# A change to a kernel

A Trainium2 kernel in raw Bass. Each change is traced through the code before it is run; then its result is given, and at the end why.

## The inputs

From the reference program:

~~~python
D_MODEL = 1024
BATCH = 1
SEQ = 256
DEPTH = 2
DEC_BATCH = 8
DEC_SEQ = 4
PAST_LEN = 256
PAGE_SIZE = 128
HEAD_DIM = 64
H_A = 8
H_B = 8
KV_B = 2
G_B = H_B // KV_B
H_IDX = 8
D_IDX = 64
MOBA_BLOCK = 256
MOBA_TOPK = 3
DSA_TOPK = 256
NUM_BUCKETS = 32
MAX_DISTANCE = 128
D_CONV = D_MODEL
CONV_W = 3
N_GROUPS = 4
EXPERTS_PER_GROUP = 8
N_EXPERTS = N_GROUPS * EXPERTS_PER_GROUP
EXPERT_TOPK = 2
D_EXPERT = D_MODEL // 2
EXPERT_ROWS = 128
MOBA_Q_CHUNK = 32
DSA_Q_CHUNK = 128
LN_EPS = 1e-5
N_ATTN_LAYERS = (DEPTH + 1) // 2
N_CONV_LAYERS = DEPTH // 2
ATTN_COLS = (H_A * HEAD_DIM, H_A * HEAD_DIM, H_A * HEAD_DIM,
             H_B * HEAD_DIM, KV_B * HEAD_DIM, KV_B * HEAD_DIM,
             H_IDX * D_IDX, D_IDX, H_IDX)
ATTN_SPLITS = tuple(int(s) for s in np.cumsum(ATTN_COLS)[:-1])
ATTN_IN = sum(ATTN_COLS)
ATTN_OUT = (H_A + H_B) * HEAD_DIM
kernel_name = 'hybrid_moba_dsa_shortconv_hmoe_step'
F32 = jnp.float32
~~~

The reference program's inputs, by name, type and shape:

~~~text
x_prompt: float32 [1, 256, 1024]
x_sample: float32 [8, 4, 1024]
cache_k_a: float32 [1, 20, 128, 8, 64]
cache_v_a: float32 [1, 20, 128, 8, 64]
cache_k_b: float32 [1, 20, 128, 2, 64]
cache_v_b: float32 [1, 20, 128, 2, 64]
cache_k_idx: float32 [1, 20, 128, 64]
state_conv: float32 [1, 8, 2, 1024]
page_table: int32 [8, 2]
rel_bias: float32 [32, 16]
w_attn_in: float32 [1, 1024, 2888]
w_attn_out: float32 [1, 1024, 1024]
w_conv_in: float32 [1, 1024, 3072]
conv_w: float32 [1, 3, 1024]
w_conv_out: float32 [1, 1024, 1024]
w_router_group: float32 [2, 1024, 4]
b_router_group: float32 [2, 4]
w_router_expert: float32 [2, 1024, 32]
b_router_expert: float32 [2, 32]
w_exp_gate: float32 [2, 32, 1024, 512]
w_exp_up: float32 [2, 32, 1024, 512]
w_exp_down: float32 [2, 32, 512, 1024]
ln_g: float32 [2, 2, 1024]
ln_b: float32 [2, 2, 1024]
~~~

## The kernel

This version passes the check below. Parts that the changes do not touch are left out, as marked.

~~~python
import math
from contextlib import ExitStack
import numpy as np
import concourse.bass as bass
from concourse import mybir
F32 = mybir.dt.float32
I32 = mybir.dt.int32
U32 = mybir.dt.uint32
ALU = mybir.AluOpType
ACT = mybir.ActivationFunctionType
AX = mybir.AxisListType
D = 1024
DC = D // 128
SEQ = 256
DEC_B, DEC_T = 8, 4
NS = DEC_B * DEC_T
NTOK = SEQ + NS
TILES = [(0, 128), (128, 128), (256, NS)]
DEPTH = 2
ALPHA = (2 * DEPTH) ** 0.25
EPS = 1e-5
PAST, PAGE = 256, 128
N_PAGES = PAST // PAGE
NK_S = PAST + DEC_T
HD, HA, HB, KVB, HI = 64, 8, 8, 2, 8
HEADS = HA + HB
# ... lines 27 to 32 left out
QK_SCALE = 1.0 / math.sqrt(HD)
NEG, TAKEN = -1e30, -3e38
ATTN_IN = 2888
NE, NG, EPG, FE = 32, 4, 8, 512
FC = FE // 128
CAP = 64
PASSES = -(-NTOK // CAP)
SLOTS = PASSES * NE * CAP
DIST0 = PAST + DEC_T - 1
TABLE_W = 388
# ... lines 43 to 63 left out
        tok = (4 * g + b) * DEC_T + q
# ... lines 65 to 85 left out
def build_in(nc, t, ctx, stage):
    def sem(name):
        return ctx.enter_context(nc.semaphore(name))
    TOTAL = 53200
    mem = ctx.enter_context(nc.sbuf_tensor("mem", [128, TOTAL], F32))
    def region(lo, hi):
        at = [lo]
        def take(*dims):
            n = int(np.prod(dims))
            a = mem[:, at[0]:at[0] + n]
            at[0] += n + n % 2
            assert at[0] <= hi, (lo, hi, at[0])
            names = "abcd"[:len(dims)]
            if len(dims) > 1:
                sizes = {x: d for x, d in zip(names[:-1], dims)}
                a = a.rearrange("p (" + " ".join(names) + ") -> p " + " ".join(names), **sizes)
            return a
        return take
    SLOT = 3 * DC * FE
    S0 = TOTAL - 3 * SLOT
    WORK = 9350
    common = region(0, WORK)
    CST = common(C_STAY)
    X = common(3, D)
    XT = common(DC, NTOK)
# ... lines 111 to 121 stand in the diff
    slots = [mem[:, S0 + k * SLOT:S0 + (k + 1) * SLOT] for k in range(3)]
    WG = [s[:, 0:4096].rearrange("p (c f) -> p c f", c=DC) for s in slots]
    WU = [s[:, 4096:8192].rearrange("p (c f) -> p c f", c=DC) for s in slots]
    WD = [s[:, 8192:12288].rearrange("p (c n) -> p c n", c=FC) for s in slots]
    slot0 = region(S0, S0 + SLOT)
# ... lines 127 to 141 stand in the diff
    MX, SUM, RIN = work(32), work(32), work(32)
    SMX, SSUM, SRIN, MX8, WVT, WV, WM, PGT, PN = work(4), work(4), work(4), work(8), work(8), work(2), work(2, 32), work(16), work(4, 32)
# ... lines 144 to 152 stand in the diff
    ZT, UB, HSB, CB, SCW, SCT, UL = cv(DC, NTOK), cv(2, SEQ + 2 + DEC_B * 6), cv(2, NTOK), cv(2, NTOK), cv(D), cv(DC, 19), cv(DC, 18)
    bank = [ctx.enter_context(nc.psum_tensor(f"bank{i}", [128, 512], F32)) for i in range(8)]
    table_d = nc.dram_tensor("bias_table", [128, 17, TABLE_W], F32).ap()
    xrows_d = [nc.dram_tensor(f"x_rows{i}", [NTOK, D], F32).ap() for i in range(DEPTH)]
    slot_tok_d = [nc.dram_tensor(f"slot_token{i}", [SLOTS, 1], I32).ap() for i in range(DEPTH)]
    yslot_d = [nc.dram_tensor(f"slot_out{i}", [NE * CAP, D], F32).ap() for i in range(DEPTH)]
    ymore_d = [nc.dram_tensor(f"slot_more{i}", [SLOTS - NE * CAP, D], F32).ap() for i in range(DEPTH)]
    ld_const, ld_x, ld_small, ld_rb, ld_ln, ld_pt, ld_wout = (sem("ld_" + n) for n in ("const", "x", "small", "rb", "ln", "pt", "wout"))
    ld_win = [sem(f"ld_win{k}") for k in range(3)]
    st_rows, st_out, st_state, st_tab, ld_bias, ld_state, ld_wco = (sem(n) for n in ("st_rows", "st_out", "st_state", "st_tab", "ld_bias", "ld_state", "ld_wco"))
    act_own, dve_own, pool_own = sem("act_own"), sem("dve_own"), sem("pool_own")
    rb_zero, rb_set, tab_psum, tab_sb = (sem(n) for n in ("rb_zero", "rb_set", "tab_psum", "tab_sb"))
    xT_psum, xT_evac, proj_psum, proj_evac = (sem(n) for n in ("xT_psum", "xT_evac", "proj_psum", "proj_evac"))
    ktok_psum, ktok_evac = sem("ktok_psum"), sem("ktok_evac")
    idx_psum, idx_relu, idx_acc, sel_ready, comb_ready = (sem(n) for n in ("idx_psum", "idx_relu", "idx_acc", "sel_ready", "comb_ready"))
# ... lines 168 to 174 stand in the diff
    smp_scored, smp_exp, smp_p, smp_T, smp_Tevac, smp_O, smp_y = (
        sem("smp_" + n) for n in ("scored", "exp", "p", "T", "Tevac", "O", "y"))
    op_psum, op_added, ln_stat, ln_rstd, ln_done = (sem(n) for n in ("op_psum", "op_added", "ln_stat", "ln_rstd", "ln_done"))
    ro_psum, ro_top, ro_exp, ro_hot, ro_rank, ro_slot = (sem("ro_" + n) for n in ("psum", "top", "exp", "hot", "rank", "slot"))
    st_x, zero_set, st_zero, scattered, ld_tok, tok_f, tok_T, tok_idx = (
        sem(n) for n in ("st_x", "zero_set", "st_zero", "scattered", "ld_tok", "tok_f", "tok_T", "tok_idx"))
# ... lines 181 to 196 stand in the diff
            n[0] += 1
            ins.then_inc(own, 1)
            eng.wait_ge(own, n[0])
        return link
    def wait(eng, s, value):
        if isinstance(value, int) and value <= 0:
            return
# ... lines 204 to 213 stand in the diff
    block = ctx.enter_context(nc.Block())
    @block.sync
    def _(sp):
# ... lines 217 to 221 left out
        for k, (lo, n) in enumerate(W_BLOCKS):
# ... lines 223 to 243 left out
        k_caches = [(t["cache_k_a"].rearrange(pages), 0, 512), (t["cache_k_b"].rearrange(pages), 512, 128),
                    (t["cache_k_idx"].rearrange("l p t d -> (l p) t d"), 640, 64)]
# ... lines 246 to 263 stand in the diff
            sp.dma_start(WU[k], t["w_exp_up"][layer, e].rearrange("(p c) f -> p c f", c=DC)).then_inc(ld_wu[k], 16)
            if free is not None:
                wait(sp, dn_psum, free)
            sp.dma_start(WD[k], t["w_exp_down"][layer, e].rearrange("(c p) n -> p c n", p=128)).then_inc(ld_wd[k], 16)
        def experts(layer):
            base = NE * layer
            sp.wait_ge(ln_done, 6 * layer + 3)
# ... lines 271 to 276 stand in the diff
                for u in range(6):
                    load_expert(layer, i, u, base + number(i, u) - 2)
            for u in range(NE % 6):
# ... lines 280 to 287 stand in the diff
                        sp.dma_start(WG[0], t["w_exp_gate"][layer, e].rearrange("(p c) f -> p c f", c=DC)).then_inc(s["w"], 16)
                        sp.dma_start(WU[0], t["w_exp_up"][layer, e].rearrange("(p c) f -> p c f", c=DC)).then_inc(s["w"], 16)
                        sp.dma_start(WD[0], t["w_exp_down"][layer, e].rearrange("(c p) n -> p c n", p=128)).then_inc(s["w"], 16)
                sp.wait_ge(s["dn"], n_more)
# ... lines 292 to 320 stand in the diff
        sp.dma_start(t["y_sample"].rearrange("b t d -> (b t) d"), X[0:NS, 2, :]).then_inc(st_out, 16)
        sp.wait_ge(st_out, 32)
# ... lines 323 to 329 stand in the diff
            pool.dma_start(slot_tok_d[layer].rearrange("(p n) o -> p (n o)", p=128), ZERO.bitcast(I32)).then_inc(st_zero, 16)
        pool.wait_ge(proj_evac, len(PROJ))
        for u in range(2 * HB):
            h, qt = HA + u // 2, u % 2
            n = 128 * (qt + 1)
# ... lines 335 to 342 stand in the diff
            wait(pool, smp_S, b - 1)
            nc.gpsimd.tensor_copy(KTB[b % 2][:, 0:4, PAST:NK_S], QKVT[:, KA:KA + 4, lo:lo + DEC_T])
# ... lines 345 to 353 left out
        def experts(layer):
# ... lines 355 to 360 left out
            for i, (_, n) in enumerate(TILES):
                for k in range(2):
                    pool.indirect_dma_start(
# ... lines 364 to 391 stand in the diff
                        n = (r - 1) * NE + e
                        pool.wait_ge(s["T"], n)
                        pool.dma_start(IDXC[0:CAP, 0:1].bitcast(I32), slot_tok_d[layer][bass.ds((r * NE + e) * CAP, CAP)]).then_inc(s["tok"], 16)
                        pool.wait_ge(s["tok"], 16 * (n + 1))
# ... lines 396 to 402 stand in the diff
            for k in range(2):
                pool.wait_ge(st_y[k], 16 * (NE // 2) * (layer + 1))
# ... lines 405 to 431 left out
    def _(act):
        link = linker(act, act_own)
        def copy(out, in_):
            return nc.scalar.copy(out, in_)
        def silu(out, in_):
            return nc.scalar.activation(out, in_, ACT.Silu)
# ... lines 438 to 440 left out
        for i in range(DEPTH):
            act.dma_start(WR[:, i, :, 0:NG], t["w_router_group"][i].rearrange("(c p) n -> p c n", p=128)).then_inc(ld_small, 16)
# ... lines 443 to 468 stand in the diff
                rows = TILES[tile][1]
                copy(V[0:rows, tile, col:col + n], src[0:rows, 0:n]).then_inc(proj_evac, 1)
# ... lines 471 to 479 left out
        for i in range(2 * HI):
# ... lines 481 to 483 left out
            nc.scalar.activation(RELU[:, i % 2, 0:n], bank[i % 2][:, 0:n], ACT.Relu).then_inc(idx_relu, 1)
# ... lines 485 to 500 stand in the diff
                copy(YT[:, u // 4, 0:SEQ], bank[4 + (u // 4) % 2][:, 0:SEQ]).then_inc(att_Oevac, 1)
# ... lines 502 to 535 left out
        def experts(layer):
            base = NE * layer
            for i in range(3):
                act.wait_ge(ro_top, 2 * (3 * layer + i) + 1)
                nc.scalar.activation(L8[0:TILES[i][1], 0:NG], L8[0:TILES[i][1], 0:NG], ACT.Exp, bias=GT[0:TILES[i][1], 0:1],
                                     accum_out=GSUM[0:TILES[i][1], i:i + 1]).then_inc(ro_exp, 1)
# ... lines 542 to 573 stand in the diff
                act.wait_ge(st_y[k], 16 * (NE // 2) * (layer + 1))
            with act.If(full > 0):
                with act.Fori(1, PASSES) as r:
# ... lines 577 to 591 stand in the diff
        evac_xT(1)
# ... lines 593 to 611 left out
    def _(dve):
        link = linker(dve, dve_own)
        V_ = nc.vector
# ... lines 615 to 638 left out
        for qt in range(2):
# ... lines 640 to 644 left out
        def score(u):
# ... lines 646 to 669 stand in the diff
        V_.memset(QAS, 0.0)
# ... lines 671 to 732 left out
        def route(layer):
# ... lines 734 to 776 left out
            link(V_.tensor_reduce(GT[0:1, 3:4], bank[7][0:1, 96:128], AX.X, ALU.max))
# ... lines 778 to 794 stand in the diff
                for u in range(6):
# ... lines 796 to 800 left out
            with dve.If(full > 0):
                with dve.Fori(1, PASSES) as r:
# ... lines 803 to 810 stand in the diff
            for i, (_, n) in enumerate(TILES):
                x, y0, y1 = X[0:n, i, :], YG[0:n, 0, :], YG[0:n, 1, :]
                done = 6 * layer + 2 * i
# ... lines 814 to 855 left out
    @block.tensor
# ... lines 857 to 863 stand in the diff
        def transpose_x(k):
# ... lines 865 to 873 left out
        for g, (load, lo, n, chunk, tile, _) in enumerate(PROJ):
# ... lines 875 to 906 left out
        def scores(u):
            h, qt = u // 2, u % 2
            n, p = 128 * (qt + 1), 64 * (h % 2)
            if h < HA:
                q, k = QA + h // 2, KA + h // 2
# ... lines 912 to 925 stand in the diff
            pe.wait_ge(att_Tevac, u + 1)
# ... lines 927 to 929 left out
            out = bank[4 + (h // 2) % 2][64 * (h % 2):64 * (h % 2) + 64, 128 * qt:128 * qt + 128]
# ... lines 931 to 940 stand in the diff
        values(2 * HEADS - 1)
# ... lines 942 to 980 left out
        for j in range(4):
# ... lines 982 to 984 left out
            tr(bank[j][0:NS, 256:384], PN[:, j, :], 128).then_inc(smp_T, 1)
# ... lines 986 to 996 stand in the diff
                for odd in range(2):
# ... lines 998 to 1004 stand in the diff
            last.then_inc(smp_O, 1)
# ... lines 1006 to 1014 left out
        def route(layer):
# ... lines 1016 to 1028 left out
                mm(bank[7][0:n, 32 * i:32 * i + 32], TRI[0:n, 0:n], HOT[0:n, i, :], start=i == 0, stop=True).then_inc(ro_rank, 1)
            for i, (_, n) in enumerate(TILES):
# ... lines 1031 to 1084 stand in the diff
            with pe.If(full > 0):
                with pe.Fori(1, PASSES) as r:
                    with pe.Fori(0, NE) as e:
# ... lines 1088 to 1100 stand in the diff
        pe.wait_ge(smp_y, 1)
# ... lines 1102 to 1161 left out
~~~

## The check

Each version is built for the chip and then run in the instruction-level simulator with its race detector on. The run must end, and the outputs must be finite and agree with the reference within bounds. A version can fail by a data race, a semaphore race, a deadlock, NaN or inf, wrong values, a read of memory that it has not written, or a refusal by the build. The simulator fills memory that was never written with NaN and refuses most reads of bytes that still belong to an earlier tile.

## Change 1, to the kernel above

~~~diff
--- before.py
+++ after.py
@@ -111,11 +111,11 @@
     LNP = common(2, D)
     WR = common(DEPTH, DC, NG + NE)
     RBI = common(DEPTH, NG + NE)
-    SLOTI, SLOTM, TOKI, IDXI, IDXC, FLAG = common(6), common(6), common(3), common(NE), common(2), common(2)
+    SLOTI, SLOTM, TOKI, IDXI, IDXC, FLAG = common(6), common(6), common(3), common(NE // 2), common(4), common(2)
     ZERO = common(SLOTS // 128)
     NEGH, L8, GT, GATE, EF, RK, QQ, SLOTF = common(1), common(8), common(6), common(6), common(6), common(6), common(6), common(6)
     TOP8, GIX, EIX, GSUM, RR, DEN = common(8), common(8), common(8), common(3), common(3), common(3)
-    HOT, HOTK, LG, PEN, RANKT, TKI, TKF = common(3, NE), common(6, NE), common(NG + NE), common(NG), common(NE), common(CAP), common(CAP)
+    HOT, HOTK, LG, PEN, RANKT, TKI, TKF = common(3, NE), common(6, NE), common(NG + NE), common(NG), common(NE), common(2 * CAP), common(2 * CAP)
     STATS, MV, VE, RSTD = common(12), common(3, 2), common(3), common(3)
     ID, TRI, ONE = CST[:, C_ID:C_ID + 128], CST[:, C_TRI:C_TRI + 128], CST[:, C_ONE:C_ONE + 128]
     IOTA = CST[:, C_IOTA:C_IOTA + NE]
@@ -127,15 +127,19 @@
     WOUT, V, KTOK = slot0(DC, D), slot0(3, 648), slot0(3, 704)
     att = region(S0 + SLOT, TOTAL)
     WIN = [att(DC, 512) for _ in range(3)]
-    QKVT, YT, BM = att(19, NTOK), att(DC, NTOK), att(17, 256)
+    att_rest = region(S0 + 2 * SLOT, TOTAL)
+    QKVT, BM = att_rest(19, NTOK), att_rest(17, 256)
+    PB, COMB = att_rest(5, 256), att_rest(4, 256)
+    YT = XT
     sample = region(S0 + SLOT, S0 + SLOT + 3 * 4096)
     KRAW = [sample(N_PAGES, 704) for _ in range(2)]
+    VRAW = [None, None, *(a[:, :, 0:640] for a in KRAW)]
     KTB = [sample(6, NK_S) for _ in range(2)]
-    VRAW = [sample(N_PAGES, 640) for _ in range(2)]
+    VRAW[0:2] = [sample(N_PAGES, 640) for _ in range(2)]
     QAS, QBS, QIS, PT = sample(4, DEC_B, 32), sample(DEC_B, 32), sample(DEC_B, 32), sample(4, 3, 128)
     RIS = [sample(NK_S) for _ in range(2)]
     work = region(WORK, S0)
-    PB, PTB, COMB, SELM, ACC, RELU = work(3, 256), work(2, 2, 128), work(2, 256), work(2, 256), work(2, 256), work(2, 256)
+    PTB, SELM, ACC, RELU = work(2, 2, 128), work(2, 256), work(2, 256), work(2, 256)
     SBIAS, SMASK, PS4, SCS = work(2, NK_S), work(NK_S), work(4, NK_S), work(NK_S + PADS_S)
     AC = work(C_END - C_STAY)
     TAB, RB = work(TABLE_W), work(17)
@@ -144,9 +148,11 @@
     REP, PAT, HM, NEW, OH = (AC[:, a - C_STAY:b - C_STAY] for a, b in (
         (C_REP, C_PAT), (C_PAT, C_HM), (C_HM, C_NEW), (C_NEW, C_OH), (C_OH, C_END)))
     moe = region(WORK, S0)
-    XG, XGT, SG, HT, YO = moe(2, D), moe(2, DC, CAP), moe(2, FC, CAP), moe(2, FC, CAP), moe(2, D)
+    XG, HID, HT, YO = moe(3, D), moe(2, FE), moe(2, FC, CAP), moe(2, D // 2)
+    XT2 = XT.rearrange("p c n -> p (c n)")
+    XGT = [a.rearrange("p (c n) -> p c n", c=DC) for a in (XT2[:, 0:DC * 2 * CAP], XT2[:, DC * 2 * CAP:2 * DC * 2 * CAP], moe(DC * 2 * CAP))]
     YG = region(WORK, S0)(2, D)
-    WC = [slots[1 + k // 3][:, 4096 * (k % 3):4096 * (k % 3 + 1)].rearrange("p (c n) -> p c n", c=DC) for k in range(6)]
+    WC = [slots[2 - 2 * (k // 3)][:, 4096 * (k % 3):4096 * (k % 3 + 1)].rearrange("p (c n) -> p c n", c=DC) for k in range(6)]
     WCO = region(S0 + SLOT, TOTAL)(DC, D)
     ULT = region(S0 + SLOT + 8192, TOTAL)(D)
     cv = region(WORK, S0)
@@ -168,7 +174,7 @@
     att_S, att_scored, att_exp, att_p, att_T, att_Tevac, att_O, att_Oevac = (
         sem("att_" + n) for n in ("S", "scored", "exp", "p", "T", "Tevac", "O", "Oevac"))
     ld_k = [sem(f"ld_k{k}") for k in range(2)]
-    ld_v = [sem(f"ld_v{k}") for k in range(2)]
+    ld_v = [sem(f"ld_v{k}") for k in range(4)]
     kt_psum, kt_evac, k_new, q_zero, q_cut, smp_S, smp_Sevac, smp_relu = (
         sem(n) for n in ("kt_psum", "kt_evac", "k_new", "q_zero", "q_cut", "smp_S", "smp_Sevac", "smp_relu"))
     w_psum, w_mat, sc_psum, sc_mask, rep_psum = (sem(n) for n in ("w_psum", "w_mat", "sc_psum", "sc_mask", "rep_psum"))
@@ -181,16 +187,16 @@
     ld_wg = [sem(f"ld_wg{k}") for k in range(3)]
     ld_wu = [sem(f"ld_wu{k}") for k in range(3)]
     ld_wd = [sem(f"ld_wd{k}") for k in range(3)]
-    gath = [sem(f"gath{k}") for k in range(2)]
-    idx_cur, xg_T, xg_evac, gu_psum, silu_done, h_done, dn_psum, y_evac = (
-        sem(n) for n in ("idx_cur", "xg_T", "xg_evac", "gu_psum", "silu_done", "h_done", "dn_psum", "y_evac"))
+    gath = [sem(f"gath{k}") for k in range(3)]
+    idx_cur, xg_zero, xg_T, xg_evac, gu_psum, silu_done, h_done, ht_T, ht_evac, dn_psum, y_evac = (
+        sem(n) for n in ("idx_cur", "xg_zero", "xg_T", "xg_evac", "gu_psum", "silu_done", "h_done", "ht_T", "ht_evac", "dn_psum", "y_evac"))
     st_y = [sem(f"st_y{k}") for k in range(2)]
     ygath = [sem(f"ygath{k}") for k in range(2)]
     y_used, pe_passed, pool_passed = sem("y_used"), sem("pe_passed"), sem("pool_passed")
     ld_wc = [sem(f"ld_wc{k}") for k in range(2)]
     cv_in_T, cv_in, cv_psum, cv_h, cv_u, cv_z, cv_lT, cv_lsb = (
         sem("cv_" + n) for n in ("in_T", "in", "psum", "h", "u", "z", "lT", "lsb"))
-    more = [{n: sem(f"more{i}_{n}") for n in ("w", "tok", "gath", "T", "Tevac", "gu", "silu", "h", "dn", "y", "st", "more")} for i in range(DEPTH)]
+    more = [{n: sem(f"more{i}_{n}") for n in ("w", "tok", "gath", "T", "Tevac", "gu", "silu", "h", "hT", "hTe", "dn", "y", "st", "more")} for i in range(DEPTH)]
     def linker(eng, own):
         n = [0]
         def link(ins):
@@ -204,10 +210,19 @@
         eng.wait_ge(s, value)
     def number(i, u):
         return 6 * i + u
+    ORDER = [(2, 1, 0), (2, 0, 1)]
+    def slot_of(layer, u):
+        return ORDER[layer][u % 3]
     def slot_loads(layer, i, u):
-        return 16 * (layer * (-(-(NE - u % 3) // 3)) + 2 * i + u // 3 + 1)
-    def pair_count(layer, i, u):
+        before = sum(1 for e in range(layer * NE) if slot_of(0, e) == slot_of(layer, u))
+        return 16 * (before + 2 * i + u // 3 + 1)
+    def store_count(layer, i, u):
         return 16 * (layer * (NE // 2) + 3 * i + u // 2 + 1)
+    def gather_count(layer, i, v):
+        before = layer * sum(1 for q in range(NE // 2) if q % 3 == v % 3)
+        return 16 * (before + i + 1)
+    AHEAD, NP, NSB = 3, 5, 4
+    S_BANKS = (0, 1, 6, 7)
     tiled = "(t p) n -> p t n"
     flat = "l b t h d -> (l b t) (h d)"
     n_more = (PASSES - 1) * NE
@@ -246,18 +261,23 @@
         v_caches = [(t["cache_v_a"].rearrange(pages), 0, 512), (t["cache_v_b"].rearrange(pages), 512, 128)]
         n_phys = k_caches[0][0].shape[0]
         sp.wait_ge(ld_pt, 16)
-        for caches, buf, ld, used, per in ((k_caches, KRAW, ld_k, kt_psum, 3), (v_caches, VRAW, ld_v, smp_O, 1)):
+        for caches, buf, ld in ((k_caches, KRAW, ld_k), (v_caches, VRAW, ld_v)):
             for b in range(DEC_B):
-                wait(sp, used, per * (b - 1))
+                if caches is k_caches:
+                    wait(sp, kt_psum, 3 * (b - 1))
+                elif b in (2, 3):
+                    sp.wait_ge(kt_psum, 3 * (DEC_B - 3 + b))
+                else:
+                    wait(sp, smp_O, b - 3)
                 for pg in range(N_PAGES):
                     page = sp.value_load(PGT[0:1, b * N_PAGES + pg:b * N_PAGES + pg + 1].bitcast(I32), min_val=0, max_val=n_phys - 1)
                     for cache, lo, n in caches:
-                        sp.dma_start(buf[b % 2][:, pg, lo:lo + n], cache[page]).then_inc(ld[b % 2], 16)
+                        sp.dma_start(buf[b % len(buf)][:, pg, lo:lo + n], cache[page]).then_inc(ld[b % len(buf)], 16)
         sp.wait_ge(st_rows, 160)
         if stage < 6:
             return
         def load_expert(layer, i, u, free=None):
-            e, k = number(i, u), u % 3
+            e, k = number(i, u), slot_of(layer, u)
             if free is not None:
                 wait(sp, gu_psum, free)
             sp.dma_start(WG[k], t["w_exp_gate"][layer, e].rearrange("(p c) f -> p c f", c=DC)).then_inc(ld_wg[k], 16)
@@ -271,6 +291,8 @@
             sp.dma_start(xrows_d[layer][0:SEQ].rearrange(tiled, p=128), X[:, 0:2, :]).then_inc(st_x, 16)
             sp.dma_start(xrows_d[layer][SEQ:NTOK], X[0:NS, 2, :]).then_inc(st_x, 16)
             load_ln(2 * layer + 1)
+            sp.wait_ge(gath[1], gather_count(layer, 0, 1))
+            load_expert(layer, 0, 2)
             for u in (3, 4, 5):
                 load_expert(layer, 0, u, base + u - 2)
             with sp.Fori(1, NE // 6) as i:
@@ -280,8 +302,8 @@
                 load_expert(layer, NE // 6, u, base + number(NE // 6, u) - 2)
             s = more[layer]
             full = sp.value_load(FLAG[0:1, layer:layer + 1].bitcast(I32), min_val=0, max_val=1)
-            sp.wait_ge(dn_psum, base + NE)
             with sp.If(full > 0):
+                sp.wait_ge(dn_psum, base + NE)
                 with sp.Fori(1, PASSES) as r:
                     with sp.Fori(0, NE) as e:
                         sp.wait_ge(s["dn"], (r - 1) * NE + e)
@@ -292,29 +314,37 @@
                 sp.wait_ge(s["st"], 16 * n_more)
             with sp.Else():
                 sp.nop()
+        sp.wait_ge(smp_Tevac, 4)
+        load_expert(0, 0, 0)
+        sp.wait_ge(smp_y, 1)
+        load_expert(0, 0, 1)
         sp.wait_ge(op_psum, 3)
-        for u in range(3):
-            load_expert(0, 0, u)
         experts(0)
         if stage < 8:
             return
-        load_expert(1, 0, 0)
         w_cv = t["w_conv_in"][0].rearrange("(c p) n -> p c n", p=128)
-        for k in range(6):
-            half, part = k // 3, k % 3
-            lo = part * D + half * 512
-            sp.dma_start(WC[k], w_cv[:, :, lo:lo + 512]).then_inc(ld_wc[half], 16)
+        def load_conv(half):
+            for part in range(3):
+                lo = part * D + half * 512
+                sp.dma_start(WC[3 * half + part], w_cv[:, :, lo:lo + 512]).then_inc(ld_wc[half], 16)
+        sp.wait_ge(gu_psum, NE - 2)
+        sp.wait_ge(dn_psum, NE - 2)
+        load_conv(0)
+        for k in range(2):
+            sp.wait_ge(ygath[k], 48)
+        load_conv(1)
         sp.wait_ge(ln_done, 6)
         load_ln(2)
+        sp.dma_start(WCO, t["w_conv_out"][0].rearrange("(c p) n -> p c n", p=128)).then_inc(ld_wco, 16)
         sp.wait_ge(cv_psum, 12)
-        sp.dma_start(WCO, t["w_conv_out"][0].rearrange("(c p) n -> p c n", p=128)).then_inc(ld_wco, 16)
+        load_expert(1, 0, 0)
+        sp.wait_ge(cv_psum, 24)
+        load_expert(1, 0, 1)
         sp.wait_ge(cv_lsb, 1)
         sp.dma_start(t["new_conv_prompt"].rearrange("l b t d -> (l b t) d"), ULT[0:2, :]).then_inc(st_state, 16)
         sp.dma_start(t["new_conv_sample"].rearrange("l b t d -> (l b t) d"), ULT[2:18, :]).then_inc(st_state, 16)
         sp.wait_ge(st_state, 32)
         sp.wait_ge(op_psum, 6)
-        for u in (1, 2):
-            load_expert(1, 0, u)
         experts(1)
         sp.wait_ge(ln_done, 12)
         sp.dma_start(t["y_prompt"][0].rearrange("(t p) d -> p t d", p=128), X[:, 0:2, :]).then_inc(st_out, 16)
@@ -323,7 +353,7 @@
     @block.gpsimd
     def _(pool):
         link = linker(pool, pool_own)
-        nc.gpsimd.memset(ZERO.bitcast(I32), 0).then_inc(zero_set, 1)
+        nc.gpsimd.memset(ZERO.bitcast(I32), NTOK).then_inc(zero_set, 1)
         nc.gpsimd.memset(NEGH, -0.5).then_inc(zero_set, 1)
         pool.wait_ge(zero_set, 2)
         for layer in range(DEPTH):
@@ -335,8 +365,8 @@
             if u == 0:
                 pool.wait_ge(ld_bias, 16 * 10)
                 pool.wait_ge(sel_ready, 2)
-            wait(pool, att_scored, 2 * HA + u - 1)
-            nc.gpsimd.tensor_tensor(COMB[:, u % 2, 0:n], BM[:, h, 256 - n:256] if qt == 0 else BM[:, h, 0:n],
+            wait(pool, att_scored, 2 * HA + u - 3)
+            nc.gpsimd.tensor_tensor(COMB[:, u % 4, 0:n], BM[:, h, 256 - n:256] if qt == 0 else BM[:, h, 0:n],
                                     SELM[:, qt, 0:n], ALU.add).then_inc(comb_ready, 1)
         for b in range(DEC_B):
             lo = SEQ + DEC_T * b
@@ -364,28 +394,30 @@
                         out=slot_tok_d[layer], out_offset=bass.IndirectOffsetOnAxis(ap=SLOTI[0:n, 2 * i + k:2 * i + k + 1].bitcast(I32), axis=0),
                         in_=TOKI[0:n, i:i + 1].bitcast(I32), in_offset=None).then_inc(scattered, 16)
             pool.wait_ge(scattered, 96 * (layer + 1))
-            pool.dma_start(TKI[0:NE, :].bitcast(I32), slot_tok_d[layer][0:NE * CAP].rearrange("(e j) o -> e (j o)", e=NE)).then_inc(ld_tok, 16)
+            pool.dma_start(TKI[0:NE // 2, :].bitcast(I32), slot_tok_d[layer][0:NE * CAP].rearrange("(e j) o -> e (j o)", e=NE // 2)).then_inc(ld_tok, 16)
+            nc.gpsimd.memset(XG, 0.0).then_inc(xg_zero, 1)
             pool.wait_ge(tok_idx, layer + 1)
             pool.wait_ge(st_x, 32 * (layer + 1))
-            def gather(i, u, free):
-                e, k = number(i, u), u % 2
-                wait(pool, xg_T, free)
-                nc.gpsimd.tensor_copy(IDXC[0:CAP, k:k + 1].bitcast(I32), IDXI[0:CAP, bass.ds(e, 1)].bitcast(I32)).then_inc(idx_cur, 1)
-                pool.wait_ge(idx_cur, base + e + 1)
+            pool.wait_ge(xg_zero, layer + 1)
+            def gather(i, v):
+                q = 3 * i + v
+                wait(pool, xg_T, base // 2 + q - 2)
+                nc.gpsimd.tensor_copy(IDXC[0:2 * CAP, v:v + 1].bitcast(I32), IDXI[0:2 * CAP, bass.ds(q, 1)].bitcast(I32)).then_inc(idx_cur, 1)
+                pool.wait_ge(idx_cur, base // 2 + q + 1)
                 pool.sem_inc(pool_passed, 1)
                 pool.indirect_dma_start(
-                    out=XG[0:CAP, k, :], out_offset=None, in_=xrows_d[layer],
-                    in_offset=bass.IndirectOffsetOnAxis(ap=IDXC[0:CAP, k:k + 1].bitcast(I32), axis=0)).then_inc(gath[k], 16)
-            for u in range(6):
-                gather(0, u, base + u - 1)
+                    out=XG[0:2 * CAP, v, :], out_offset=None, in_=xrows_d[layer],
+                    in_offset=bass.IndirectOffsetOnAxis(ap=IDXC[0:2 * CAP, v:v + 1].bitcast(I32), axis=0),
+                    bounds_check=NTOK - 1, oob_is_err=False).then_inc(gath[v], 16)
+            for v in range(3):
+                gather(0, v)
             with pool.Fori(1, NE // 6) as i:
-                for u in range(6):
-                    gather(i, u, base + number(i, u) - 1)
-            for u in range(NE % 6):
-                gather(NE // 6, u, base + number(NE // 6, u) - 1)
+                for v in range(3):
+                    gather(i, v)
+            gather(NE // 6, 0)
             s = more[layer]
             full = pool.value_load(FLAG[0:1, layer:layer + 1].bitcast(I32), min_val=0, max_val=1)
-            pool.wait_ge(xg_T, base + NE)
+            pool.wait_ge(xg_T, (base + NE) // 2)
             with pool.If(full > 0):
                 with pool.Fori(1, PASSES) as r:
                     with pool.Fori(0, NE) as e:
@@ -396,7 +428,8 @@
                         pool.sem_inc(pool_passed, 1)
                         pool.indirect_dma_start(
                             out=XG[0:CAP, 0, :], out_offset=None, in_=xrows_d[layer],
-                            in_offset=bass.IndirectOffsetOnAxis(ap=IDXC[0:CAP, 0:1].bitcast(I32), axis=0)).then_inc(s["gath"], 16)
+                            in_offset=bass.IndirectOffsetOnAxis(ap=IDXC[0:CAP, 0:1].bitcast(I32), axis=0),
+                            bounds_check=NTOK - 1, oob_is_err=False).then_inc(s["gath"], 16)
                 pool.wait_ge(s["st"], 16 * n_more)
             with pool.Else():
                 pool.nop()
@@ -443,26 +476,29 @@
             act.dma_start(WR[:, i, :, NG:NG + NE], t["w_router_expert"][i].rearrange("(c p) n -> p c n", p=128)).then_inc(ld_small, 16)
             act.dma_start(RBI[:, i, 0:NG], t["b_router_group"][i].partition_broadcast(128)).then_inc(ld_small, 16)
             act.dma_start(RBI[:, i, NG:NG + NE], t["b_router_expert"][i].partition_broadcast(128)).then_inc(ld_small, 16)
+        def load_biases():
+            act.wait_ge(st_tab, 16)
+            def skew(offset, dims):
+                return bass.AP(tensor=table_d.tensor, offset=offset, ap=dims)
+            pitch = 17 * TABLE_W
+            act.dma_start(BM, skew(DIST0 - 128, [[pitch - 1, 128], [TABLE_W, 17], [1, 256]])).then_inc(ld_bias, 16)
+            for q in range(4):
+                for g in range(2):
+                    act.dma_start(SBIAS[32 * q:32 * q + 32, g, :],
+                                  skew(DIST0 - PAST + 8 * g * TABLE_W, [[TABLE_W, 8], [pitch - 1, 4], [1, NK_S]])).then_inc(ld_bias, 16)
+            act.dma_start(SMASK[0:NS, :], skew(DIST0 - PAST + 16 * TABLE_W, [[4 * pitch, 8], [pitch - 1, 4], [1, NK_S]])).then_inc(ld_bias, 16)
+        def evac_xT(k):
+            for c in range(DC):
+                act.wait_ge(xT_psum, DC * k + c + 1)
+                copy(XT[:, c, :], bank[c % 4][:, 0:NTOK]).then_inc(xT_evac, 1)
         act.wait_ge(tab_psum, 1)
         copy(TAB[0:17, :], bank[7][0:17, 0:TABLE_W]).then_inc(tab_sb, 1)
         act.wait_ge(tab_sb, 1)
         act.dma_start(table_d.rearrange("p h n -> h p n"), TAB[0:17, :].unsqueeze(1).to_broadcast([17, 128, TABLE_W])).then_inc(st_tab, 16)
-        act.wait_ge(st_tab, 16)
-        def skew(offset, dims):
-            return bass.AP(tensor=table_d.tensor, offset=offset, ap=dims)
-        pitch = 17 * TABLE_W
-        act.dma_start(BM, skew(DIST0 - 128, [[pitch - 1, 128], [TABLE_W, 17], [1, 256]])).then_inc(ld_bias, 16)
-        for q in range(4):
-            for g in range(2):
-                act.dma_start(SBIAS[32 * q:32 * q + 32, g, :],
-                              skew(DIST0 - PAST + 8 * g * TABLE_W, [[TABLE_W, 8], [pitch - 1, 4], [1, NK_S]])).then_inc(ld_bias, 16)
-        act.dma_start(SMASK[0:NS, :], skew(DIST0 - PAST + 16 * TABLE_W, [[4 * pitch, 8], [pitch - 1, 4], [1, NK_S]])).then_inc(ld_bias, 16)
-        def evac_xT(k):
-            for c in range(DC):
-                act.wait_ge(xT_psum, DC * k + c + 1)
-                copy(XT[:, c, :], bank[c % 4][:, 0:NTOK]).then_inc(xT_evac, 1)
         evac_xT(0)
         for g, (_, _, n, chunk, tile, col) in enumerate(PROJ):
+            if g == 12:
+                load_biases()
             act.wait_ge(proj_psum, g + 1)
             src = bank[4 + g % 4]
             if chunk is None:
@@ -485,16 +521,17 @@
         def exps(u):
             n = 128 * (u % 2 + 1)
             act.wait_ge(att_scored, u + 1)
-            nc.scalar.activation(PB[:, u % 3, 0:n], PB[:, u % 3, 0:n], ACT.Exp, bias=MX[:, u:u + 1],
+            nc.scalar.activation(PB[:, u % NP, 0:n], PB[:, u % NP, 0:n], ACT.Exp, bias=MX[:, u:u + 1], scale=-1.0,
                                  accum_out=SUM[:, u:u + 1]).then_inc(att_exp, 1)
         def evac_T(u):
             act.wait_ge(att_T, u + 1)
             wait(act, att_O, u - 1)
             copy(PTB[:, u % 2, 0:u % 2 + 1, :], bank[2 + u % 2][:, 0:128 * (u % 2 + 1)].rearrange("p (a b) -> p a b", b=128)).then_inc(att_Tevac, 1)
-        exps(0)
+        for u in range(AHEAD):
+            exps(u)
         for u in range(2 * HEADS):
-            if u + 1 < 2 * HEADS:
-                exps(u + 1)
+            if u + AHEAD < 2 * HEADS:
+                exps(u + AHEAD)
             evac_T(u)
             if u % 4 == 3:
                 act.wait_ge(att_O, u + 1)
@@ -542,32 +579,42 @@
                 act.wait_ge(ro_top, 2 * (3 * layer + i) + 2)
                 nc.scalar.activation(RR[0:TILES[i][1], i:i + 1], TOP8[0:TILES[i][1], 1:2], ACT.Exp,
                                      bias=GT[0:TILES[i][1], 1:2]).then_inc(ro_exp, 1)
-            def gathered(i, u, last=False):
+            def store(row0, table, y, done):
+                return act.dma_start(table[bass.ds(row0, CAP)].rearrange("j (h n) -> h j n", h=2),
+                                     y).then_inc(done, 16)
+            def gathered(i, v):
+                Q = base // 2 + 3 * i + v
+                act.wait_ge(xg_T, Q + 1)
+                wait(act, gu_psum, 2 * Q - 4)
+                for half in range(2):
+                    last = copy(XGT[v][:, 4 * half:4 * half + 4, :],
+                                bank[half][:, 0:8 * CAP].rearrange("p (c n) -> p c n", c=4))
+                last.then_inc(xg_evac, 1)
+            def output(i, u):
                 E, k = base + number(i, u), u % 2
-                act.wait_ge(xg_T, E + 1)
-                wait(act, gu_psum, E - 1)
-                copy(XGT[:, k, :, :], bank[k][:, 0:DC * CAP].rearrange("p (c n) -> p c n", c=DC)).then_inc(xg_evac, 1)
-            def rest(i, u, nxt):
+                act.wait_ge(dn_psum, E + 1)
+                wait(act, st_y[k], store_count(layer, i, u) - 16)
+                copy(YO[0:2 * CAP, k, :], bank[6 + k][0:2 * CAP, :]).then_inc(y_evac, 1)
+                act.wait_ge(y_evac, E + 1)
+                store(number(i, u) * CAP, yslot_d[layer], YO[0:2 * CAP, k, :], st_y[k])
+            def step(i, u, before, nxt):
                 E, k = base + number(i, u), u % 2
                 act.wait_ge(gu_psum, E + 1)
-                wait(act, h_done, E - 1)
-                silu(SG[:, k, :, :], bank[2 + k][:, 0:FC * CAP].rearrange("p (f n) -> p f n", f=FC)).then_inc(silu_done, 1)
+                wait(act, ht_T, E - 1)
+                silu(HID[CAP:2 * CAP, k, :], bank[2 + k][0:CAP, :]).then_inc(silu_done, 1)
+                if before is not None:
+                    output(*before)
                 if nxt is not None:
                     gathered(*nxt)
-                act.wait_ge(dn_psum, E + 1)
-                wait(act, st_y[k], pair_count(layer, i, u) - 16)
-                copy(YO[0:CAP, k, 0:512], bank[4 + 2 * k][0:CAP, :])
-                copy(YO[0:CAP, k, 512:D], bank[5 + 2 * k][0:CAP, :]).then_inc(y_evac, 1)
-                act.wait_ge(y_evac, E + 1)
-                act.dma_start(yslot_d[layer][bass.ds(number(i, u) * CAP, CAP)], YO[0:CAP, k, :]).then_inc(st_y[k], 16)
             gathered(0, 0)
             for u in range(6):
-                rest(0, u, (0, u + 1) if u < 5 else (1, 0))
+                step(0, u, (0, u - 1) if u else None, (0, u // 2 + 1) if u in (0, 2) else (1, 0) if u == 4 else None)
             with act.Fori(1, NE // 6) as i:
                 for u in range(6):
-                    rest(i, u, (i, u + 1) if u < 5 else (i + 1, 0))
+                    step(i, u, (i, u - 1) if u else (i - 1, 5), (i, u // 2 + 1) if u in (0, 2) else (i + 1, 0) if u == 4 else None)
             for u in range(NE % 6):
-                rest(NE // 6, u, (NE // 6, u + 1) if u + 1 < NE % 6 else None)
+                step(NE // 6, u, (NE // 6, u - 1) if u else (NE // 6 - 1, 5), None)
+            output(NE // 6, NE % 6 - 1)
             s = more[layer]
             full = act.value_load(FLAG[0:1, layer:layer + 1].bitcast(I32), min_val=0, max_val=1)
             for k in range(2):
@@ -577,15 +624,14 @@
                     with act.Fori(0, NE) as e:
                         n = (r - 1) * NE + e
                         act.wait_ge(s["T"], n + 1)
-                        copy(XGT[:, 0, :, :], bank[0][:, 0:DC * CAP].rearrange("p (c n) -> p c n", c=DC)).then_inc(s["Tevac"], 1)
+                        copy(XGT[0][:, :, 0:CAP], bank[0][:, 0:DC * CAP].rearrange("p (c n) -> p c n", c=DC)).then_inc(s["Tevac"], 1)
                         act.wait_ge(s["gu"], n + 1)
-                        silu(SG[:, 0, :, :], bank[2][:, 0:FC * CAP].rearrange("p (f n) -> p f n", f=FC)).then_inc(s["silu"], 1)
+                        silu(HID[CAP:2 * CAP, 0, :], bank[2][0:CAP, :]).then_inc(s["silu"], 1)
                         act.wait_ge(s["dn"], n + 1)
                         act.wait_ge(s["st"], 16 * n)
-                        copy(YO[0:CAP, 0, 0:512], bank[4][0:CAP, :])
-                        copy(YO[0:CAP, 0, 512:D], bank[5][0:CAP, :]).then_inc(s["y"], 1)
+                        copy(YO[0:2 * CAP, 0, :], bank[6][0:2 * CAP, :]).then_inc(s["y"], 1)
                         act.wait_ge(s["y"], n + 1)
-                        act.dma_start(ymore_d[layer][bass.ds(n * CAP, CAP)], YO[0:CAP, 0, :]).then_inc(s["st"], 16)
+                        store(n * CAP, ymore_d[layer], YO[0:2 * CAP, 0, :], s["st"])
                 act.wait_ge(s["st"], 16 * n_more)
             with act.Else():
                 act.nop()
@@ -646,24 +692,24 @@
             h, qt = u // 2, u % 2
             n = 128 * (qt + 1)
             dve.wait_ge(att_S, u + 1)
-            wait(dve, att_T, u - 2)
+            wait(dve, att_T, u - NP + 1)
             if h < HA:
                 bias = BM[:, h, 128:256] if qt == 0 else BM[:, h, :]
             else:
                 dve.wait_ge(comb_ready, u - 2 * HA + 1)
-                bias = COMB[:, u % 2, 0:n]
-            link(V_.tensor_tensor_reduce(PB[:, u % 3, 0:n], bank[u % 2][:, 0:n], bias, QK_SCALE, -3e38,
-                                         ALU.add, ALU.max, MX[:, u:u + 1]))
-            V_.tensor_scalar(MX[:, u:u + 1], MX[:, u:u + 1], -1.0, None, ALU.mult).then_inc(att_scored, 1)
+                bias = COMB[:, u % 4, 0:n]
+            V_.tensor_tensor_reduce(PB[:, u % NP, 0:n], bank[S_BANKS[u % NSB]][:, 0:n], bias, -QK_SCALE, 3e38,
+                                    ALU.add, ALU.min, MX[:, u:u + 1]).then_inc(att_scored, 1)
         def norm(u):
             n = 128 * (u % 2 + 1)
             dve.wait_ge(att_exp, u + 1)
             link(V_.reciprocal(RIN[:, u:u + 1], SUM[:, u:u + 1]))
-            V_.tensor_scalar(PB[:, u % 3, 0:n], PB[:, u % 3, 0:n], RIN[:, u:u + 1], None, ALU.mult).then_inc(att_p, 1)
-        score(0)
+            V_.tensor_scalar(PB[:, u % NP, 0:n], PB[:, u % NP, 0:n], RIN[:, u:u + 1], None, ALU.mult).then_inc(att_p, 1)
+        for u in range(AHEAD):
+            score(u)
         for u in range(2 * HEADS):
-            if u + 1 < 2 * HEADS:
-                score(u + 1)
+            if u + AHEAD < 2 * HEADS:
+                score(u + AHEAD)
             norm(u)
         if stage < 4:
             return
@@ -778,17 +824,19 @@
             link(V_.tensor_scalar(GT[0:1, 4:5], GT[0:1, 3:4], float(CAP), None, ALU.is_gt))
             V_.tensor_copy(FLAG[0:1, layer:layer + 1].bitcast(I32), GT[0:1, 4:5]).then_inc(ro_slot, 1)
             dve.wait_ge(ld_tok, 16 * (layer + 1))
-            V_.tensor_copy(TKF[0:NE, :], TKI[0:NE, :].bitcast(I32)).then_inc(tok_f, 1)
+            V_.tensor_copy(TKF[0:NE // 2, :], TKI[0:NE // 2, :].bitcast(I32)).then_inc(tok_f, 1)
             dve.wait_ge(tok_T, layer + 1)
-            V_.tensor_copy(IDXI[0:CAP, :].bitcast(I32), bank[6][0:CAP, 0:NE]).then_inc(tok_idx, 1)
+            V_.tensor_copy(IDXI[0:2 * CAP, :].bitcast(I32), bank[6][0:2 * CAP, 0:NE // 2]).then_inc(tok_idx, 1)
         def experts(layer):
             base = NE * layer
             def hidden(i, u):
                 E, k = base + number(i, u), u % 2
                 dve.wait_ge(silu_done, E + 1)
+                h = HID[CAP:2 * CAP, k, :]
+                V_.tensor_tensor(h, h, bank[2 + k][CAP:2 * CAP, :], ALU.mult).then_inc(h_done, 1)
+                dve.wait_ge(ht_T, E + 1)
                 wait(dve, dn_psum, E - 1)
-                V_.tensor_tensor(HT[:, k, :, :], SG[:, k, :, :],
-                                 bank[2 + k][:, FC * CAP:2 * FC * CAP].rearrange("p (f n) -> p f n", f=FC), ALU.mult).then_inc(h_done, 1)
+                V_.tensor_copy(HT[:, k, :, :], bank[4 + k][:, 0:FC * CAP].rearrange("p (f n) -> p f n", f=FC)).then_inc(ht_evac, 1)
             for u in range(6):
                 hidden(0, u)
             with dve.Fori(1, NE // 6) as i:
@@ -803,8 +851,9 @@
                     with dve.Fori(0, NE) as e:
                         n = (r - 1) * NE + e
                         dve.wait_ge(s["silu"], n + 1)
-                        V_.tensor_tensor(HT[:, 0, :, :], SG[:, 0, :, :],
-                                         bank[2][:, FC * CAP:2 * FC * CAP].rearrange("p (f n) -> p f n", f=FC), ALU.mult).then_inc(s["h"], 1)
+                        V_.tensor_tensor(HID[CAP:2 * CAP, 0, :], HID[CAP:2 * CAP, 0, :], bank[2][CAP:2 * CAP, :], ALU.mult).then_inc(s["h"], 1)
+                        dve.wait_ge(s["hT"], n + 1)
+                        V_.tensor_copy(HT[:, 0, :, :], bank[4][:, 0:FC * CAP].rearrange("p (f n) -> p f n", f=FC)).then_inc(s["hTe"], 1)
                 dve.wait_ge(s["st"], 16 * n_more)
             with dve.Else():
                 dve.nop()
@@ -857,7 +906,7 @@
     def _(pe):
         mm = nc.tensor.matmul
         def tr(out, in_, n):
-            return nc.tensor.transpose(out, in_, ID[0:n, 0:n])
+            return nc.tensor.transpose(out, in_, ID[0:n, 0:n] if n is not None else ID[CAP:2 * CAP, CAP:2 * CAP])
         pe.wait_ge(ld_const, 32)
         pe.wait_ge(ld_rb, 16)
         mm(bank[7][0:17, 0:TABLE_W], RB[0:33, :], OH[0:33, :], start=True, stop=True).then_inc(tab_psum, 1)
@@ -912,14 +961,14 @@
             else:
                 b = h - HA
                 q, k = QB + b // 2, KB if b % 2 == b // (HB // KVB) else KBS
-            wait(pe, att_scored, u - 1)
-            mm(bank[u % 2][:, 0:n], QKVT[p:p + 64, q, 128 * qt:128 * qt + 128], QKVT[p:p + 64, k, 0:n],
+            wait(pe, att_scored, u - NSB + 1)
+            mm(bank[S_BANKS[u % NSB]][:, 0:n], QKVT[p:p + 64, q, 128 * qt:128 * qt + 128], QKVT[p:p + 64, k, 0:n],
                start=True, stop=True).then_inc(att_S, 1)
         def transpose_p(u):
             pe.wait_ge(att_p, u + 1)
             wait(pe, att_Tevac, u - 1)
             for kt in range(u % 2 + 1):
-                last = tr(bank[2 + u % 2][:, 128 * kt:128 * kt + 128], PB[:, u % 3, 128 * kt:128 * kt + 128], 128)
+                last = tr(bank[2 + u % 2][:, 128 * kt:128 * kt + 128], PB[:, u % NP, 128 * kt:128 * kt + 128], 128)
             last.then_inc(att_T, 1)
         def values(u):
             h, qt = u // 2, u % 2
@@ -931,10 +980,11 @@
             for kt in range(qt + 1):
                 last = mm(out, V[:, kt, col:col + 64], PTB[:, u % 2, kt, :], start=kt == 0, stop=kt == qt)
             last.then_inc(att_O, 1)
-        scores(0)
+        for u in range(AHEAD):
+            scores(u)
         for u in range(2 * HEADS):
-            if u + 1 < 2 * HEADS:
-                scores(u + 1)
+            if u + AHEAD < 2 * HEADS:
+                scores(u + AHEAD)
             transpose_p(u)
             if u >= 1:
                 values(u - 1)
@@ -986,11 +1036,11 @@
         pe.wait_ge(smp_Tevac, 4)
         for b in range(DEC_B):
             g, r0 = b // 4, 32 * (b % 4)
-            pe.wait_ge(ld_v[b % 2], 16 * 4 * (b // 2 + 1))
+            pe.wait_ge(ld_v[b % 4], 16 * 4 * (b // 4 + 1))
             for c in range(4):
                 out = bank[4][:, 32 * b + 8 * c:32 * b + 8 * c + 8]
                 for kt in range(3):
-                    v = VRAW[b % 2][:, kt, 128 * c:128 * c + 128] if kt < 2 else V[0:NS, 2, 128 * c:128 * c + 128]
+                    v = VRAW[b % 4][:, kt, 128 * c:128 * c + 128] if kt < 2 else V[0:NS, 2, 128 * c:128 * c + 128]
                     p = PT[:, g, kt, r0 + 8 * c:r0 + 8 * c + 8] if kt < 2 else PT[0:NS, g, 2, r0 + 8 * c:r0 + 8 * c + 8]
                     mm(out, v, p, start=kt == 0, stop=kt == 2)
             for kv in range(2):
@@ -998,7 +1048,7 @@
                     out = bank[5][64 * odd:64 * odd + 64, 16 * b + 8 * kv:16 * b + 8 * kv + 8].rearrange("p (i q) -> p i q", i=2)
                     for kt in range(3):
                         k_rows = 128 if kt < 2 else NS
-                        v = (VRAW[b % 2][:, kt, 512 + 64 * kv:576 + 64 * kv] if kt < 2
+                        v = (VRAW[b % 4][:, kt, 512 + 64 * kv:576 + 64 * kv] if kt < 2
                              else V[0:NS, 2, 512 + 64 * kv:576 + 64 * kv])
                         p = PT[0:k_rows, 2 + g, kt, r0 + 16 * kv:r0 + 16 * kv + 16].rearrange("p (i o q) -> p i o q", i=2, o=2)[:, :, odd, :]
                         last = mm(out, v, p, start=kt == 0, stop=kt == 2)
@@ -1031,54 +1081,68 @@
                 last = mm(bank[7][0:1, 96:128], ONE[0:n, 0:1], HOT[0:n, i, :], start=i == 0, stop=i == 2)
             last.then_inc(ro_rank, 1)
             pe.wait_ge(tok_f, layer + 1)
-            tr(bank[6][0:CAP, 0:NE], TKF[0:NE, :], NE).then_inc(tok_T, 1)
+            tr(bank[6][0:2 * CAP, 0:NE // 2], TKF[0:NE // 2, :], NE // 2).then_inc(tok_T, 1)
             pe.wait_ge(tok_idx, layer + 1)
         def experts(layer):
             base = NE * layer
-            def transpose_rows(x, out):
+            def transpose_rows(x, n, outs):
+                per = DC // len(outs)
                 for c in range(DC):
-                    last = tr(out[:, CAP * c:CAP * c + CAP], x.rearrange("n (p c) -> n p c", c=DC)[:, :, c], CAP)
+                    last = tr(outs[c // per][:, n * (c % per):n * (c % per) + n], x.rearrange("n (p c) -> n p c", c=DC)[:, :, c], n)
                 return last
             def gate_up(x, wg, wu, out, up_ready=None):
-                for part, w in ((0, wg), (1, wu)):
-                    if part == 1 and up_ready is not None:
+                for c in range(DC):
+                    mm(out[0:CAP, :], x[:, c, :], wg[:, c, :], start=c == 0, stop=c == DC - 1)
+                    if c == 0 and up_ready is not None:
                         pe.wait_ge(*up_ready)
-                    for f in range(FC):
-                        for c in range(DC):
-                            lo = CAP * (FC * part + f)
-                            last = mm(out[:, lo:lo + CAP], w[:, c, 128 * f:128 * f + 128], x[:, c, :], start=c == 0, stop=c == DC - 1)
+                    last = mm(out[CAP:2 * CAP, :], x[:, c, :], wu[:, c, :], start=c == 0, stop=c == DC - 1)
                 return last
-            def down(h, wd, outs):
-                for half in range(2):
-                    for f in range(FC):
-                        last = mm(outs[half][0:CAP, :], h[:, f, :], wd[:, f, 512 * half:512 * half + 512], start=f == 0, stop=f == FC - 1)
+            def transpose_h(h, out):
+                for f in range(FC):
+                    last = tr(out[:, CAP * f:CAP * f + CAP], h[:, 128 * f:128 * f + 128], None)
                 return last
-            def gathered(i, u):
-                E, k = base + number(i, u), u % 2
-                pe.wait_ge(gath[k], pair_count(layer, i, u))
-                wait(pe, xg_evac, E - 1)
+            def down(h, wd, out):
+                for f in range(FC):
+                    for half in range(2):
+                        last = mm(out[CAP * half:CAP * half + CAP, :], h[:, f, :], wd[:, f, 512 * half:512 * half + 512],
+                                  start=f == 0, stop=f == FC - 1)
+                return last
+            def gathered(i, v):
+                Q = base // 2 + 3 * i + v
+                pe.wait_ge(gath[v], gather_count(layer, i, v))
+                wait(pe, xg_evac, Q)
                 pe.sem_inc(pe_passed, 1)
-                transpose_rows(XG[0:CAP, k, :], bank[k]).then_inc(xg_T, 1)
-            def rest(i, u, nxt):
-                E, k, s = base + number(i, u), u % 2, u % 3
-                pe.wait_ge(xg_evac, E + 1)
+                transpose_rows(XG[0:2 * CAP, v, :], 2 * CAP, (bank[0], bank[1])).then_inc(xg_T, 1)
+            def output(i, u):
+                E, k, s = base + number(i, u), u % 2, slot_of(layer, u)
+                pe.wait_ge(ht_evac, E + 1)
+                wait(pe, y_evac, E - 1)
+                pe.wait_ge(ld_wd[s], slot_loads(layer, i, u))
+                down(HT[:, k, :, :], WD[s], bank[6 + k]).then_inc(dn_psum, 1)
+            def step(i, u, before, nxt):
+                E, k, s, v = base + number(i, u), u % 2, slot_of(layer, u), u // 2
+                pe.wait_ge(xg_evac, base // 2 + 3 * i + v + 1)
                 wait(pe, h_done, E - 1)
                 pe.wait_ge(ld_wg[s], slot_loads(layer, i, u))
-                gate_up(XGT[:, k, :, :], WG[s], WU[s], bank[2 + k], (ld_wu[s], slot_loads(layer, i, u))).then_inc(gu_psum, 1)
+                gate_up(XGT[v][:, :, CAP * k:CAP * k + CAP], WG[s], WU[s], bank[2 + k],
+                        (ld_wu[s], slot_loads(layer, i, u))).then_inc(gu_psum, 1)
+                if before is not None:
+                    output(*before)
+                pe.wait_ge(h_done, E + 1)
+                wait(pe, ht_evac, E - 1)
+                pe.sem_inc(pe_passed, 1)
+                transpose_h(HID[CAP:2 * CAP, k, :], bank[4 + k]).then_inc(ht_T, 1)
                 if nxt is not None:
                     gathered(*nxt)
-                pe.wait_ge(h_done, E + 1)
-                wait(pe, y_evac, E - 1)
-                pe.wait_ge(ld_wd[s], slot_loads(layer, i, u))
-                down(HT[:, k, :, :], WD[s], (bank[4 + 2 * k], bank[5 + 2 * k])).then_inc(dn_psum, 1)
             gathered(0, 0)
             for u in range(6):
-                rest(0, u, (0, u + 1) if u < 5 else (1, 0))
+                step(0, u, (0, u - 1) if u else None, (0, u // 2 + 1) if u in (0, 2) else (1, 0) if u == 4 else None)
             with pe.Fori(1, NE // 6) as i:
                 for u in range(6):
-                    rest(i, u, (i, u + 1) if u < 5 else (i + 1, 0))
+                    step(i, u, (i, u - 1) if u else (i - 1, 5), (i, u // 2 + 1) if u in (0, 2) else (i + 1, 0) if u == 4 else None)
             for u in range(NE % 6):
-                rest(NE // 6, u, (NE // 6, u + 1) if u + 1 < NE % 6 else None)
+                step(NE // 6, u, (NE // 6, u - 1) if u else (NE // 6 - 1, 5), None)
+            output(NE // 6, NE % 6 - 1)
             s = more[layer]
             full = pe.value_load(FLAG[0:1, layer:layer + 1].bitcast(I32), min_val=0, max_val=1)
             pe.wait_ge(y_evac, base + NE)
@@ -1088,13 +1152,16 @@
                         n = (r - 1) * NE + e
                         pe.wait_ge(s["gath"], 16 * (n + 1))
                         pe.sem_inc(pe_passed, 1)
-                        transpose_rows(XG[0:CAP, 0, :], bank[0]).then_inc(s["T"], 1)
+                        transpose_rows(XG[0:CAP, 0, :], CAP, (bank[0],)).then_inc(s["T"], 1)
                         pe.wait_ge(s["Tevac"], n + 1)
                         pe.wait_ge(s["w"], 48 * (n + 1))
-                        gate_up(XGT[:, 0, :, :], WG[0], WU[0], bank[2]).then_inc(s["gu"], 1)
+                        gate_up(XGT[0][:, :, 0:CAP], WG[0], WU[0], bank[2]).then_inc(s["gu"], 1)
                         pe.wait_ge(s["h"], n + 1)
+                        pe.sem_inc(pe_passed, 1)
+                        transpose_h(HID[CAP:2 * CAP, 0, :], bank[4]).then_inc(s["hT"], 1)
+                        pe.wait_ge(s["hTe"], n + 1)
                         pe.wait_ge(s["y"], n)
-                        down(HT[:, 0, :, :], WD[0], (bank[4], bank[5])).then_inc(s["dn"], 1)
+                        down(HT[:, 0, :, :], WD[0], bank[6]).then_inc(s["dn"], 1)
                 pe.wait_ge(s["st"], 16 * n_more)
             with pe.Else():
                 pe.nop()
~~~

### Trace

1. Hunks in order.
 - IDXI, IDXC, TKI, TKF are resized for expert pairs.
 - YT now aliases XT. PB and COMB move beside QKVT and BM in slot 2. VRAW gains two buffers on KRAW.
 - XG has 3 buffers, HID replaces SG, YO is halved, XGT lies partly on XT. WC moves from slots 1 and 2 to slots 2 and 0.
 - ld_v becomes 4, gath 3; xg_zero, ht_T, ht_evac, hT, hTe are new.
 - ORDER and `slot_of` renumber weight slots; the counts are rewritten.
 - sp: V prefetch, early expert loads, `dn_psum` wait moved into the If, conv loads split.
 - Pool: sentinel NTOK, XG memset, paired gathers with a bounds check.
 - ACT, DVE, PE: bias loads moved; attention 3 ahead over 4 banks; expert pipeline with gate on partitions 0–63, up on 64–127, then a transpose of the hidden rows.

2. Space. SLOT is 3*8*512 = 12288 and S0 is 53200-36864 = 16336. `att_rest` takes 5472+4352+1280+1024 = 12128 of 12288 words. `sample` takes 2816+3120+2560+1024+256+256+1536+520 = 12088 of 12288. `moe` takes 3072+1024+512+1024+1024 = 6656 of 6986. XGT uses 2048 of XT's 2304. In `common` the printed takes after CST sum to 8914 words, so C_STAY may be at most 436. The printed constants need 128*3+32 = 416; C_STAY itself is left out. The sum fits if nothing more than 20 words stands there.

3. Attention. Is a PB slot overwritten early? Score u reuses the slot of u-5 and waits `att_T` u-4, which covers transpose u-5. S banks: u reuses u-4 and PE waits `att_scored` u-3. COMB: u reuses u-4, pool waits 2*HA+u-3. All three counts are exact. The sign flip: DVE now keeps the minimum of the negated scores, and ACT uses `scale=-1.0` with that minimum as bias, so the exponent is s-max as before.

4. V buffers. For b=2 the page goes to KRAW[0], last read for K batch 6; `kt_psum` 3*(8-3+2) = 21 covers seven batches. For b=3 the value is 24. For b=4, `smp_O` ≥ 1 frees buffer 0; for b=7, ≥ 4 frees buffer 3. PE waits 64*(b//4+1), four DMAs a batch. These agree.

5. Early expert loads. Expert 0 goes to slot 2, over QKVT, BM, PB and COMB, after `smp_Tevac` 4, when the printed PE stream has passed the prompt attention and the sample scores. Expert 1 goes to slot 1 after `smp_y`, which PE's value products precede. Expert 2 goes to slot 0 (WOUT, V, KTOK) after the second pair's gather, which lies behind routing. No access left behind was found in the printed lines.

6. Gather pipeline. Pool waits `xg_T` q-2: for q=3 that is 1, freeing XG[0]; for q=15, 13, freeing pair 12. ACT waits `gu_psum` 2Q-4: for Q=3, 2, both experts of pair 0. Layer 0 makes gathers 6, 5, 5 on the three semaphores, the numbers that `gather_count` adds for layer 1. Skipped rows were zeroed by the memset under `xg_zero`, so no NaN is read there.

7. Expert operands. Gate and up accumulate in the same bank but on different 32-partition quadrants; the Trainium skill says the written-bits are cleared per bank and quadrant, so interleaved groups there do not disturb each other. The same holds for `down`, whose halves use partitions 0–63 and 64–127. The DVE product has HID and the bank both from partition 64. The transpose uses `ID[CAP:2*CAP, CAP:2*CAP]`, which matches its start. The store pairs a [128,512] source with an (h j n) view; element order agrees, and how the builder matches the two shapes is not printed.

8. Slots and loads. Layer 0: u%3 = 0, 1, 2 go to slots 2, 1, 0. Loads in layer 0 per slot: slot 2 eleven (experts 0,3,…,30), slot 1 eleven (…,31), slot 0 ten (…,29). `slot_loads` counts the same. Refill e waits `gu_psum` e-2 and `dn_psum` e-2, meaning expert e-3 is done. For e=30 this is 28, for e=31 it is 29.

9. The removed wait. Before, `sp.wait_ge(dn_psum, base + NE)` stood ahead of the If. Now it runs only when `full > 0`. On the Else path sp goes from issuing expert 31's loads to:
 `sp.wait_ge(gu_psum, NE - 2)`, `sp.wait_ge(dn_psum, NE - 2)`, `load_conv(0)`.
Both values are 30. `WC[k] = slots[2 - 2 * (k // 3)]…`, so WC[0..2] fill all of slot 2: words 0–4095 (WG[2]), 4096–8191 (WU[2]), 8192–12287 (WD[2]). Who still uses slot 2? Expert 30: `number(5, 0)` = 30, `slot_of(0, 0)` = 2.

10. Is expert 30 finished at 30? At first sight `gu_psum` 30 covers only experts 0–29. PE's order in `step(5, 0, (4, 5), None)` is gate_up for 30, then output for 29, whose `down` brings `dn_psum` to 30. The Trainium skill's TensorE page has matmuls start and complete in program order, so the gate and up reads of slot 2 are done by then. WG[2] and WU[2] close.
 WD[2] does not. Expert 30's `down` stands in `output` called from `step(5, 1, (5, 0), None)`, after gate_up for expert 31, and raises `dn_psum` to 31. At 30 it has not been ordered before sp.

11. Does another line order it? Expert 30's WD load itself was issued on sp and only PE waits for it, through `ld_wd[2]`. sp waits for neither that nor `dn_psum` 31. So the WC[2] DMA writes words 8192–12287 with nothing ordering it against the WD[2] load of expert 30 or against PE's reads in `down`. The DMA page of the Trainium skill states that two DMAs from one queue are not ordered in their writes. The count 30 would suit slot 0, whose last user is expert 29, but the first half goes to slot 2.

12. Which branch runs? FLAG is 1 only if some expert has more than 64 rows. 288 tokens with 2 experts each give 576 rows, 18 per expert on average, so Else is by far the likelier. On the If branch sp waits `dn_psum` 32 and the race is absent.

13. Remaining conv loads. The second half, into slot 0, waits both `ygath` at 48, behind all expert stores. WCO goes to slot 1 after `ln_done` 6, behind expert 31. Expert (1,0,0) refills slot 2 after `cv_psum` 12 and (1,0,1) slot 0 after 24. No second fault shows.

14. Weighing: the printed counts elsewhere are exact. The WC[2] load over WD[2] in layer 0 is unordered whenever no expert overflows, whatever the timing, and a detector working on ordering should report it; wrong conv or expert values would be the consequence on unlucky timing. The forecast is a data race in SBUF.

Verdict before the run: it fails with a data race (chance of passing: 8 in 100).

### Result

The version failed with a data race.

~~~text
RaceCondition: Single-core race (core 0)
WRITE(mem) without proper synchronization with prior op WRITE(mem) that updates ld_wd2 to 176, but this WRITE only waited on ld_wd2 >= 160. Both are SDMA packets (numbered per (queue, engine) ring, over the whole run, in the order their producers registered them): prior is packets on HWDGE queue of SP (qSPDynamicHW) engines 0,1,2,3,4,5,6,7,8,9,10,11,12,13,14,15 (#200 on engine 0); current is packets on HWDGE queue of SP (qSPDynamicHW) engines 0,1,2,3,4,5,6,7,8,9,10,11,12,13,14,15 (#206 on engine 0): same ring (engine 0), but no packet from #200 up to (not including) #206 carries DMB or WB, and [cut]
Prior Instruction I-898 :  SP DMACopy wait:S[dn_psum]>=28 out=[dt.float32@mem_set+49104:[[53200, 128], [1024, 4], [1, 1024]]] in=[dt.float32@w_exp_down_set+15728640:[[1024, 128], [131072, 4], [1, 1024]]] queue=qSPDynamicHW mode=Copy oob_is_err=True cce_op=AluOpType.bypass single_packet=False ant_dge_precooked=True  update:S[ld_wd2]+=16
Current Instruction I-953 :  SP DMACopy out=[dt.float32@mem_set+49104:[[53200, 128], [512, 8], [1, 512]]] in=[dt.float32@w_conv_in_set+2048:[[3072, 128], [393216, 8], [1, 512]]] queue=qSPDynamicHW mode=Copy oob_is_err=True cce_op=AluOpType.bypass single_packet=False ant_dge_precooked=True  update:S[ld_wc0]+=16
~~~

## Trying a fix

Steps 9 to 11 found this fault. I-898 is expert 30's WD[2] load (`ld_wd2` 176, word 49104), I-953 the WC[2] load. `dn_psum` 30 leads back only to `ld_wd2` 160, expert 27; 31 supplies the missing order. The message's tail is cut.

~~~diff
--- before.py
+++ after.py
@@ -329,5 +329,5 @@
                 sp.dma_start(WC[3 * half + part], w_cv[:, :, lo:lo + 512]).then_inc(ld_wc[half], 16)
         sp.wait_ge(gu_psum, NE - 2)
-        sp.wait_ge(dn_psum, NE - 2)
+        sp.wait_ge(dn_psum, NE - 1)
         load_conv(0)
         for k in range(2):
~~~

PE raises `dn_psum` to 31 after waiting for `ld_wd2` 176 and finishing expert 30's `down`, so both the load's write and the reads of WD[2] precede `load_conv(0)`. Expert 31's loads are already issued, so no deadlock arises, and no space changes. Slot 0 waits for `ygath`, slot 1 for `ln_done`, which cover their last experts. The remaining risk is a hidden later fault in the convolution or layer 1, where several lines are left out; a pass is likely. Chance of passing: 79 in 100.

The patched version passed the check.

The run confirms that waiting for `dn_psum` 31 removes the race and that the layout and the later loads pass in the simulator; the patched version was not run on a chip. The patch cures the fault and keeps the change. `WC[0]` and `WC[1]` needed only 30 but now wait for 31 too. The `gu_psum` wait before it is implied by the new one.

## Why change 1 failed

The rule is that a DMA over a buffer must be ordered after the last load into it and after that load's last reader. The writes of two DMAs from one queue are not ordered without a completion wait, so issuing both loads on sp is no substitute. Before the change, `sp.wait_ge(dn_psum, base + NE)` ahead of the If supplied that order on both branches. A chip would be exposed too: `down` could read conv weights.

The trace in hindsight. The forecast was right. Steps 9 to 11 decided it. The message names the write against the earlier load, one of the two pairs step 11 gave; PE's read in `down` is not in the message. Recounted: 11, 11 and 10 loads, refill wait 28, space totals 12128, 12088, 6656 and 8914, V waits 21 and 24. Step 6 is loose: the memset zeroes `XG` once a layer, so from q = 3 on a skipped row may hold an earlier pair's finite row instead of zeros; that no NaN is read still holds. Step 2 rested on the unprinted C_STAY and step 13 on left-out lines. The runs show that the build accepted the layout, and the patched version, with the same regions and the same slot order, settles those doubts for the simulator. No second fault showed.

To carry over. When a full-completion wait is moved into a branch and a buffer is reused earlier under a smaller count, find the last user of that exact slot and check that the count covers its final read and its own load. In a pipeline that runs the last stage one step late, test gate, up and down separately.
